# A change to a kernel

A Trainium2 kernel in Tile. Each change is traced through the code before it is run; then its result is given, and at the end why.

## The inputs

From the reference program:

~~~python
D_MODEL = 1024
BATCH = 1
SEQ = 512
DEPTH = 2
CHUNK = 64
Q_BLOCK = 128
N_MIXERS = 2
MEM_LEN = 256
MEM_WIDTH = D_MODEL // 4
MEM_HEADS = 4
MEM_HEAD_DIM = MEM_WIDTH // MEM_HEADS
TOKEN_WIDTH = D_MODEL - MEM_WIDTH
MIX_WIDTH = TOKEN_WIDTH + MEM_WIDTH
DIFF_HEAD_DIM = 64
DIFF_HEADS = TOKEN_WIDTH // (2 * DIFF_HEAD_DIM)
DIFF_PROJ = 3 * TOKEN_WIDTH + MEM_WIDTH
GLA_HEADS = 4
GLA_V_DIM = TOKEN_WIDTH // GLA_HEADS
GLA_K_DIM = GLA_V_DIM // 2
GLA_GATE_RANK = 16
GLA_GATE_TAU = 16.0
GLA_PROJ = 2 * GLA_HEADS * GLA_K_DIM + 2 * TOKEN_WIDTH + GLA_GATE_RANK + MEM_WIDTH
REL_BUCKETS = 32
REL_MAX_DIST = 128
D_FF = ((8 * D_MODEL // 3 + 127) // 128) * 128
CONV_WIDTH = 3
EPS = 1e-6
N_DIFF_LAYERS = (DEPTH + N_MIXERS - 1) // N_MIXERS
N_GLA_LAYERS = DEPTH // N_MIXERS
kernel_name = 'hybrid_diffattn_gla_memxattn_convffn'
_drawn_inputs = setup_inputs
def setup_inputs(seed: int = 0) -> dict:
    key = jax.random.key(seed)
    ks = jax.random.split(key, 21)
    f32 = jnp.float32
    def nrm(k, shape, scale):
        return jax.random.normal(k, shape, f32) * scale
    def gain(k, shape):
        return 1.0 + 0.05 * jax.random.normal(k, shape, f32)
    return {
        'x': nrm(ks[0], (BATCH, SEQ, D_MODEL), 1.0),
        'mem': nrm(ks[1], (BATCH, MEM_LEN, D_MODEL), 1.0),
        'rel_bias': nrm(ks[2], (REL_BUCKETS, DIFF_HEADS), 0.5),
        'attn_norm': gain(ks[3], (DEPTH, D_MODEL)),
        'ffn_norm': gain(ks[4], (DEPTH, D_MODEL)),
        'mem_norm': gain(ks[5], (DEPTH, D_MODEL)),
        'w_in_diff': nrm(ks[6], (N_DIFF_LAYERS, D_MODEL, DIFF_PROJ), D_MODEL ** -0.5),
        'diff_qk_norm': gain(ks[7], (N_DIFF_LAYERS, 2, DIFF_HEAD_DIM)),
        'diff_lambda': nrm(ks[8], (N_DIFF_LAYERS, 4, DIFF_HEAD_DIM), 0.1),
        'diff_out_norm': gain(ks[9], (N_DIFF_LAYERS, 2 * DIFF_HEAD_DIM)),
        'w_in_gla': nrm(ks[10], (N_GLA_LAYERS, D_MODEL, GLA_PROJ), D_MODEL ** -0.5),
        'gla_gate_w': nrm(ks[11], (N_GLA_LAYERS, GLA_GATE_RANK, GLA_HEADS * GLA_K_DIM), GLA_GATE_RANK ** -0.5),
        'gla_gate_b': nrm(ks[12], (N_GLA_LAYERS, GLA_HEADS * GLA_K_DIM), 0.1),
        'gla_out_norm': gain(ks[13], (N_GLA_LAYERS, GLA_V_DIM)),
        'w_mem_kv': nrm(ks[14], (DEPTH, D_MODEL, 2 * MEM_WIDTH), D_MODEL ** -0.5),
        'mem_qk_norm': gain(ks[15], (DEPTH, 2, MEM_HEAD_DIM)),
        'w_out': nrm(ks[16], (DEPTH, MIX_WIDTH, D_MODEL), MIX_WIDTH ** -0.5),
        'w_up': nrm(ks[17], (DEPTH, D_MODEL, 2 * D_FF), D_MODEL ** -0.5),
        'conv_w': nrm(ks[18], (DEPTH, CONV_WIDTH, 2 * D_FF), CONV_WIDTH ** -0.5),
        'conv_b': nrm(ks[19], (DEPTH, 2 * D_FF), 0.02),
        'w_down': nrm(ks[20], (DEPTH, D_FF, D_MODEL), D_FF ** -0.5),
    }
def setup_inputs(seed=0):
    import zlib
    import numpy as np
    out = dict(_drawn_inputs(seed))
    spreads = {}
    factors = {'mem_norm': 8.0,
     'gla_gate_b': 3.493,
     'gla_out_norm': 12.316,
     'mem_qk_norm': 8.0,
     'conv_b': 2.956}
    for name, (base, spread) in spreads.items():
        noise = np.random.default_rng([zlib.crc32(name.encode()), seed]).standard_normal(out[name].shape)
        drawn = base * np.exp(spread * noise) if base else spread * noise
        out[name] = __import__('jax').numpy.asarray(drawn.astype(out[name].dtype))
    for name, factor in factors.items():
        out[name] = (out[name] * factor).astype(out[name].dtype)
    return out
~~~

## The kernel

This version passes the check below.

~~~python
import math
from bisect import bisect
from collections import deque
from contextlib import ExitStack
from itertools import cycle
import concourse.bass as bass
import concourse.tile as tile
from concourse import mybir
from concourse._compat import with_exitstack
F32 = mybir.dt.float32
F32R = mybir.dt.float32r
I32 = mybir.dt.int32
AF = mybir.ActivationFunctionType
ALU = mybir.AluOpType
AX = mybir.AxisListType
PSUM = bass.MemoryType.PSUM
DRAM = bass.MemoryType.DRAM
D = 1024
S = 512
KT = D // 128
NB = S // 128
MEM = 256
DFF = 2816
NJ = 2 * DFF // 128
EPS = 1e-6
LAM_INIT = 0.8 - 0.6 * math.exp(-0.3 * 0)
WTILE = 1024
HALVES = (6, 5)
XS = 36
WB = 5
STEPS, FILL = (14, 20, 26), (2.9, 1.2, 0.8, 1.3)
K8 = tuple(range(KT))
C4 = tuple(range(4))
PASS = ([[(c, (0, 1, 2)) for c in C4], [(c, (3, 6, 7, 4, 5)) for c in C4]],
        [[(c, (0, 1, 2, 6, 7)) for c in (0, 1, 2)] + [(3, (0, 1, 2))],
         [(c, (3, 4, 5)) for c in (0, 1, 2)] + [(3, (6, 7, 3, 4, 5))]])
def _pieces():
    plan = []
    def piece(key, name, i, ks, *ranges):
        plan.append((key, name, i, ks, ranges))
    for l in range(2):
        if l == 0:
            w = "w_in_diff"
            piece(("qk", 0), w, 0, K8, (0, 256), (768, 1024))
            piece(("vm", 0), w, 0, K8, (1536, 1792), (2304, 2560))
            piece(("qk", 1), w, 0, K8, (256, 512), (1024, 1280))
            piece(("kv", 0), "w_mem_kv", 0, K8, (0, 512))
            piece(("v", 1), w, 0, K8, (1792, 2304))
            piece(("qk", 2), w, 0, K8, (512, 768), (1280, 1536))
            piece(("kv", 1), "w_mem_kv", 1, K8, (0, 512))
        else:
            w = "w_in_gla"
            piece(("gm", 1), w, 0, K8, (2304, 2576))
            for c in range(5):
                piece(("g", c), w, 0, K8, (512 * c, min(512 * c + 512, 2304)))
        for i, part in enumerate(PASS[l]):
            for c, ks in part:
                piece(("o", l, i, c), "w_out", l, ks, (256 * c, 256 * c + 256))
        base = 0
        for nq in HALVES:
            for q in range(base, base + nq):
                piece(("ua", l, q), "w_up", l, K8, (256 * q, 256 * q + 256))
                piece(("ug", l, q), "w_up", l, K8, (DFF + 256 * q, DFF + 256 * q + 256))
            for c in range(4):
                piece(("dn", l, base, c), "w_down", l, tuple(range(2 * base, 2 * base + 2 * nq)),
                      (256 * c, 256 * c + 256))
            base += nq
    return plan
def _blocks():
    out = []
    for key, name, i, ks, ranges in _pieces():
        w = sum(b - a for a, b in ranges)
        step = WTILE // w
        out.append([(name, i, ks[j:j + step], ranges, w) for j in range(0, len(ks), step)])
    return out
class Filler:
    def __init__(self):
        self.q = deque()
        self.credit = 0.0
    def add(self, cost, fn):
        self.q.append((cost, fn))
    def mark(self, name):
        self.q.append((0.0, name))
    def _pop(self):
        cost, fn = self.q.popleft()
        if isinstance(fn, str):
            return fn
        fn()
        self.credit -= cost
        return None
    def fill(self, us):
        self.credit = min(self.credit, 0.0) + us
        while self.q and (self.credit > 0 or isinstance(self.q[0][1], str)):
            self._pop()
    def need(self, name):
        if any(fn == name for _, fn in self.q):
            credit = self.credit
            while self._pop() != name:
                pass
            self.credit = credit
    def flush(self):
        while self.q:
            self._pop()
        self.credit = 0.0
@with_exitstack
def trunk(ctx, tc, head_d, x_t, mem_t, wpack, cols_a_d, cols_d, conv_d, gate_d, rel_bias, diff_lambda, consts, onehot, out):
    nc = tc.nc
    mm = nc.tensor.matmul
    V, A, G = nc.vector, nc.scalar, nc.gpsimd
    perm = ctx.enter_context(tc.tile_pool(name="perm", bufs=1))
    xs = ctx.enter_context(tc.tile_pool(name="xs", bufs=1))
    wp = ctx.enter_context(tc.tile_pool(name="wp", bufs=2))
    cp = ctx.enter_context(tc.tile_pool(name="cp", bufs=4))
    ps = ctx.enter_context(tc.tile_pool(name="ps", bufs=2, space=PSUM))
    dr = ctx.enter_context(tc.tile_pool(name="dr", bufs=1, space=DRAM))
    ctx.enter_context(tc.manual_schedule(engines={mybir.EngineType.PE}))
    def bank(tag):
        return ps.tile([128, 512], F32, name=f"ps_{tag}", tag=tag)
    def xtile():
        return xs.tile([128, S], F32, name="xt", tag="xs", bufs=XS)
    def split_tiles(pool=None, tag="xs", bufs=XS):
        pool = pool or xs
        return (pool.tile([128, S], F32R, name=tag + "h", tag=tag, bufs=bufs),
                pool.tile([128, S], F32R, name=tag + "l", tag=tag, bufs=bufs))
    def small(name, bufs=None):
        return cp.tile([128, 16], F32, name=name, tag=name, bufs=bufs)
    def blk(b, w=128):
        return slice(w * b, w * b + w)
    C = perm.tile([128, 768], F32, name="C")
    ident, U, BEU = C[:, 0:128], C[:, 128:256], C[:, 256:384]
    MP, MF = C[:, 384:512].bitcast(I32), C[:, 512:640].bitcast(I32)
    ones = C[:, 640:768]
    eps = perm.tile([128, 1], F32, name="eps")
    V.memset(eps, EPS)
    def transpose(dst, src):
        n = src.shape[0]
        nc.tensor.transpose(dst, src, ident[:n, :n])
    def tables(name):
        tc.keep_in_program_order(A.preload_act_table_set(name))
    def newton(v, y, t):
        V.tensor_mul(t, y, y)
        V.scalar_tensor_tensor(t, t, -0.5, v, op0=ALU.mult, op1=ALU.mult)
        V.scalar_tensor_tensor(y, t, 1.5, y, op0=ALU.add, op1=ALU.mult)
    def rsqrt(src, n, inv, on_dve=False, y=None):
        v, t = small("rs_v")[:, :n], small("rs_t")[:, :n]
        y = small("rs_y")[:, :n] if y is None else y
        V.tensor_scalar(v, src, inv, EPS, op0=ALU.mult, op1=ALU.add)
        if on_dve:
            V.tensor_scalar(t.bitcast(I32), v.bitcast(I32), 1, None, op0=ALU.logical_shift_right)
            V.tensor_scalar(y.bitcast(I32), t.bitcast(I32), -1.0, 1597463007.0, op0=ALU.mult, op1=ALU.add)
            newton(v, y, t)
            newton(v, y, t)
        else:
            A.activation(y, src, AF.Ln, scale=inv, bias=eps)
            A.activation(y, y, AF.Exp, scale=-0.5)
        newton(v, y, t)
        return y
    plan, blocks, made = _pieces(), _blocks(), []
    at = [0]
    def split_weights(c, raw, hi, lo, pin=False):
        ins = A.copy(hi[:, c], raw[:, c])
        if pin:
            tc.keep_in_program_order(ins)
        V.tensor_sub(lo[:, c], raw[:, c], hi[:, c].bitcast(F32))
    def raw_tile():
        return wp.tile([128, WTILE], F32, name="raw", tag="raw", bufs=3)
    def load_raw(raw, n):
        nc.sync.dma_start(raw[:, :n], wpack[at[0], :, :n])
        at[0] += 1
        return raw
    def make_piece(raws=None, between=None):
        parts = []
        for i, (_, _, kk, _, w) in enumerate(blocks[len(made)]):
            n = len(kk)
            raw = load_raw(raw_tile(), n * w) if raws is None else raws[i]
            hi, lo = (wp.tile([128, WTILE], F32R, name=t, tag=t, bufs=WB) for t in ("whi", "wlo"))
            if between is not None and i == 3:
                between()
            split_weights(slice(0, n * w), raw, hi, lo, len(made) == 2)
            parts += [(hi[:, blk(j, w)], lo[:, blk(j, w)]) for j in range(n)]
        made.append(parts)
    used = [0]
    def weights(key):
        i = used[0]
        assert plan[i][0] == key, (plan[i][0], key)
        while len(made) < min(i + 2, len(plan)):
            make_piece()
        used[0] += 1
        parts, made[i] = made[i], None
        return parts
    def split(hi, lo, src, gain):
        A.activation(hi, src, AF.Copy, scale=gain)
        V.scalar_tensor_tensor(lo, src, gain, hi.bitcast(F32), op0=ALU.mult, op1=ALU.subtract)
    F = Filler()
    def gemm(sh, sl, nb, key, w, evac, hook=None):
        got, open_ = [], {}
        def unit(b, k0, k1):
            if not got:
                got.extend(weights(key))
            if k0 == 0:
                open_[b] = bank("mm")[:, :w]
            p = open_[b]
            for k in range(k0, k1):
                hi, lo = got[k]
                mm(p, sh[k][:, blk(b)], hi, start=k == 0, stop=False)
                mm(p, sh[k][:, blk(b)], lo, start=False, stop=False)
                mm(p, sl[k][:, blk(b)], hi, start=False, stop=k == KT - 1)
            if k1 == KT:
                if hook is not None and b == 0:
                    hook()
                evac(b, open_.pop(b))
        for b in range(nb):
            for k in range(0, KT, 2):
                F.add(6 * w / 2370.0, lambda b=b, k=k: unit(b, k, k + 2))
    def product(p, parts, n, pairs, ids=None):
        ids = range(len(parts)) if ids is None else ids
        first, last = (ids[0], ids[-1]) if len(ids) == len(parts) else (0, len(parts) - 1)
        for i in ids:
            (hi, lo), (bh, bl) = parts[i], pairs[i]
            mm(p, hi[:, blk(n)], bh, start=i == first, stop=False)
            mm(p, hi[:, blk(n)], bl, start=False, stop=False)
            mm(p, lo[:, blk(n)], bh, start=False, stop=i == last)
    xT = [None] * KT
    xh, xl = [None] * KT, [None] * KT
    xres = dr.tile([KT, 128, S], F32, name="xres")
    bias_d = dr.tile([6, 640], F32, name="bias_d")
    cols_a = perm.tile([128, 32], F32, name="cols_a")
    cols = perm.tile([128, 26], F32, name="cols")
    cv = [perm.tile([128, 4, NJ], F32, name=f"cv{l}") for l in range(2)]
    gw = perm.tile([96, 384], F32, name="gw")
    nlam = perm.tile([128, 1], F32, name="nlam")
    kmT = [perm.tile([128, 2, MEM], F32, name=f"kmT{l}") for l in range(2)]
    vm = [perm.tile([128, 2, MEM], F32, name=f"vm{l}") for l in range(2)]
    r_x = perm.tile([128, 3, 4], F32, name="r_x")
    r_mem = perm.tile([128, 2], F32, name="r_mem")
    def col(i, t=cols):
        return t[:, i:i + 1]
    c_attn = lambda l, k: col(8 * l + k, cols_a)
    c_mem = lambda l, k: col(16 + 8 * l + k, cols_a)
    c_ffn = lambda l, k: col(8 * l + k)
    c_dq, c_dk = col(16), col(17)
    c_mq = lambda l: col(18 + 2 * l)
    c_mk = lambda l: col(19 + 2 * l)
    c_do = col(22)
    c_go = lambda t: col(23 + t)
    def group_norm(pool, y, nb, ng, d, on_dve=False):
        ss = small("ss")
        for b in range(0, nb, 2):
            sq = xtile()[:, :2 * ng * d]
            A.activation(sq, y[:, b:b + 2].rearrange("p b n -> p (b n)"), AF.Square)
            V.reduce_sum(ss[:, b * ng:(b + 2) * ng], sq.rearrange("p (g d) -> p g d", d=d), axis=AX.X)
        r = rsqrt(ss[:, :nb * ng], nb * ng, 1.0 / d, on_dve)
        yv = y.rearrange("p b (g d) -> p (b g) d", d=d)
        V.tensor_mul(yv, yv, r.unsqueeze(2).to_broadcast([128, nb * ng, d]))
    def bias_rows(rb, oh, bs):
        for c in (slice(0, 512), slice(512, 640)):
            n = c.stop - c.start
            p = bank("lg")
            mm(p[:6, :n], rb, oh[:, c], start=True, stop=True)
            V.tensor_copy(bs[c.start // 512], p[:6, :n])
    def lam(lv, lp):
        l2 = small("l2")[:, :2]
        lv4 = lv.rearrange("p (a c b) -> p a c b", a=2, c=2)
        V.tensor_mul(lp, lv4[:, :, 0], lv4[:, :, 1])
        V.reduce_sum(l2, lp, axis=AX.X)
        A.activation(l2, l2, AF.Exp)
        V.scalar_tensor_tensor(nlam, l2[:, 1:2], -LAM_INIT, l2[:, 0:1], op0=ALU.add, op1=ALU.subtract)
    tables("natural_log_exp_and_others")
    memT = [xtile() for _ in range(4)]
    first = [bank("mm"), bank("mm"), bank("sm"), bank("sm")]
    def squares(src, acc):
        sq = xtile()
        A.activation(sq, src, AF.Square)
        if acc[0] is not None:
            V.tensor_add(sq, sq, acc[0])
        acc[0] = sq
    def token_rsqrt(tag, sq, nb, y, on_dve=False):
        p = bank(tag)
        for b in range(nb):
            mm(p[:, b:b + 1], sq[:, blk(b)], ones[:, 0:1], start=True, stop=True)
        return rsqrt(p[:, :nb], nb, 1.0 / D, on_dve, y=y)
    def small_vectors():
        for c in (c_dq, c_mq(0), c_mq(1)):
            V.tensor_scalar_mul(c, c, 0.125)
        V.tensor_scalar_mul(c_do, c_do, 1.0 - LAM_INIT)
        for t in range(3):
            V.tensor_scalar_mul(c_go(t), c_go(t), 0.5)
        lam(lv, xtile()[:, 0:128].rearrange("p (a b) -> p a b", a=2))
    E = mybir.EngineType
    load = nc.sync.dma_start
    with tc.tile_pool(name="ini", bufs=1) as ip, tc.manual_schedule(engines={E.Activation, E.DVE, E.Pool, E.SP}):
        idle = ip.tile([128, 512], F32, name="idle")
        rb = ip.tile([32, 6], F32, name="rb")
        oh = ip.tile([32, 640], F32, name="oh")
        bs = xtile()[:6], xtile()[:6, :128]
        lv = xtile()[:, :256]
        G.memset(idle, 0.0)
        p = bank("tp")
        for n in (512, 320):
            mm(p[:, :n], idle[:, 0:128], idle[:, :n], start=True, stop=True)
        raws = [ip.tile([128, WTILE], F32, name=f"raw{i}") for i in range(4)]
        A.dma_start(raws[0][:, blk(0, S)], wpack[0, :, blk(0, S)])
        head = ip.tile([128, 32 + S], F32, name="head")
        for c in (slice(0, 32 + S // 2), slice(32 + S // 2, 32 + S)):
            load(head[:, c], head_d[:, c])
        xT[0] = head[:, 32:]
        for k in range(1, KT):
            xT[k] = xtile()
            load(xT[k], x_t[k])
            load(raws[k // 2][:, blk(k % 2, S)], wpack[k // 2, :, blk(k % 2, S)])
        load(cols_a, cols_a_d)
        at[0] = 4
        load(C[:, 640:768], consts[:, 640:768])
        load(rb, rel_bias)
        load(oh, onehot)
        second = [load_raw(raw_tile(), WTILE) for _ in range(3)]
        load(cols, cols_d)
        load(lv, diff_lambda[0].rearrange("a b -> (a b)").partition_broadcast(128))
        parts, acc, split_w = [], [None], [None]
        made.append(parts)
        def operands(k):
            if k % 2 == 0:
                split_w[0] = [wp.tile([128, WTILE], F32R, name=n, tag=n, bufs=WB) for n in ("whi", "wlo")]
            c = blk(k % 2, S)
            hi, lo = split_w[0]
            xh[k], xl[k] = split_tiles()
            if k == 0:
                V.tensor_copy(hi[:, c], raws[0][:, c])
                V.tensor_sub(lo[:, c], raws[0][:, c], hi[:, c].bitcast(F32))
                for t in (blk(0, S // 2), blk(1, S // 2)):
                    split(xh[0][:, t], xl[0][:, t], xT[0][:, t], col(0, head))
            else:
                split(xh[k], xl[k], xT[k], col(k, head))
                split_weights(c, raws[k // 2], hi, lo)
            parts.append((hi[:, c], lo[:, c]))
            squares(xT[k], acc)
        operands(0)
        for k in range(KT):
            if k + 1 < KT:
                operands(k + 1)
            if k == 0:
                second.append(load_raw(raws[0], WTILE))
            if k == 4:
                bias_rows(rb, oh, bs)
            if k == KT - 2:
                make_piece(second, lambda: token_rsqrt("lg", acc[0], NB, r_x[:, 0]))
                weights(("qk", 0))
                small_vectors()
                for c in range(2):
                    load(bias_d[:, 512 * c:min(512 * c + 512, 640)], bs[c])
            hi, lo = parts[k]
            terms = (xh[k], hi), (xh[k], lo), (xl[k], hi)
            todo = [(b, i) for b in range(NB) for i in range(3)]
            for b, i in sorted(todo, key=lambda bi: bi[1]) if k == 0 else todo:
                xp, w = terms[i]
                mm(first[b], xp[:, blk(b)], w, start=k == 0 and i == 0, stop=k == KT - 1 and i == 2)
    load(C[:, 0:640], consts[:, 0:640])
    for i in range(4):
        load(memT[i], mem_t[i])
    for l in range(2):
        load(cv[l].rearrange("p a b -> p (a b)"), conv_d[l])
    G.memset(gw, 0.0)
    for b in range(3):
        load(gw[32 * b:32 * b + 17], gate_d)
    mem_acc = [None]
    def mem_squares():
        for i in range(4):
            squares(memT[i], mem_acc)
        sq = mem_acc[0]
        V.tensor_add(sq[:, 0:256], sq[:, 0:256], sq[:, 256:512])
    def mem_kv(l):
        hs, ls = [None] * KT, [None] * KT
        km = [None]
        def operands():
            if l == 0:
                mem_squares()
            km[0] = xtile().rearrange("p (b n) -> p b n", b=2)
            for k in range(KT):
                if k % 2 == 0:
                    mh, ml = split_tiles()
                c = blk(k % 2, 256)
                hs[k], ls[k] = mh[:, c], ml[:, c]
                split(hs[k], ls[k], memT[k // 2][:, c], c_mem(l, k))
        def ev(b, p):
            A.activation(km[0][:, b], p[:, :256], AF.Copy, scale=r_mem[:, b:b + 1])
            A.activation(vm[l][:, b], p[:, 256:], AF.Copy, scale=r_mem[:, b:b + 1])
        def keys():
            F.need(f"kv{l}")
            p = bank("lg")
            for hp in range(2):
                for b in range(2):
                    transpose(p[:, 256 * hp + 128 * b:256 * hp + 128 * b + 128], km[0][:, b, blk(hp)])
            A.activation(kmT[l].rearrange("p a b -> p (a b)"), p, AF.Copy, scale=c_mk(l))
        gemm(hs, ls, 2, ("kv", l), 512, ev,
             (lambda: token_rsqrt("lg", mem_acc[0], 2, r_mem)) if l == 0 else None)
        F.add(0.0, lambda: group_norm(None, km[0], 2, 4, 64))
        F.mark(f"kv{l}")
        return operands, keys
    class MemAttn:
        def __init__(self, pool, l, qm, mix, on_dve):
            self.pool, self.l, self.qm, self.mix, self.on_dve = pool, l, qm, mix, on_dve
            self.live = {}
        def norm(self):
            group_norm(self.pool, self.qm, NB, 4, 64, self.on_dve)
        def queries(self):
            self.qT = [xtile() for _ in range(2)]
            for hp in range(2):
                p = bank("tp")
                for b in range(NB):
                    transpose(p[:, blk(b)], self.qm[:, b, blk(hp)])
                A.activation(self.qT[hp], p, AF.Copy, scale=c_mq(self.l))
        def logits(self, b):
            sm, rc = small("smm")[:, :4], small("rcm")[:, :4]
            pl = bank("lg"), bank("lg")
            for hp in range(2):
                for j in range(2):
                    hh = blk(j, 64)
                    mm(pl[j][:, blk(hp, 256)], self.qT[hp][hh, blk(b)], kmT[self.l][hh, hp], start=True, stop=True)
            for j in range(2):
                nm = small("nmm")
                V.tensor_reduce(nm[:, :2], pl[j].rearrange("p (a b) -> p a b", a=2), axis=AX.X, op=ALU.max,
                                negate=True)
                pe = xtile()
                for hp in range(2):
                    A.activation(pe[:, blk(hp, 256)], pl[j][:, blk(hp, 256)], AF.Exp, bias=nm[:, hp:hp + 1],
                                 accum_out=sm[:, 2 * j + hp:2 * j + hp + 1])
                V.reciprocal(rc[:, blk(j, 2)], sm[:, blk(j, 2)])
                pv = pe.rearrange("p (a b) -> p a b", a=2)
                V.tensor_mul(pv, pv, rc[:, blk(j, 2)].unsqueeze(2).to_broadcast([128, 2, 256]))
                self.live[2 * b + j] = pe
        def turn(self, u):
            pe = self.live[u]
            pt = bank("tp")
            for t in range(4):
                transpose(pt[:, blk(t)], pe[:, blk(t)])
            pT = xtile()
            (V.tensor_copy if self.l or u % 2 == 0 else A.copy)(pT, pt)
            self.live[u] = pT
        def values(self, b):
            if b == 0:
                for hp in range(2):
                    self.mix[6 + hp] = split_tiles()
            pT = self.live.pop(2 * b), self.live.pop(2 * b + 1)
            po = bank("sm")
            for hp in range(2):
                for kb in range(2):
                    for j in range(2):
                        mm(po[blk(j, 64), blk(hp)], vm[self.l][:, kb, blk(2 * hp + j, 64)],
                           pT[j][:, blk(2 * hp + kb)], start=kb == 0, stop=kb == 1)
            for hp in range(2):
                mh, ml = self.mix[6 + hp]
                split(mh[:, blk(b)], ml[:, blk(b)], po[:, blk(hp)], 1.0)
    def diff_layer(pool, mix, acc):
        r = r_x[:, 0]
        qm = pool.tile([128, NB, MEM], F32, name="qm", bufs=1)
        v0 = pool.tile([128, NB, 256], F32, name="v0", bufs=1)
        v12 = pool.tile([128, NB, 512], F32, name="v12", bufs=1)
        vs = [v0, v12[:, :, 0:256], v12[:, :, 256:512]]
        qk = {}
        def halves(d0, d1):
            def ev(b, p):
                A.activation(d0[:, b], p[:, :256], AF.Copy, scale=r[:, b:b + 1])
                A.activation(d1[:, b], p[:, 256:], AF.Copy, scale=r[:, b:b + 1])
            return ev
        def project_qk(pr):
            qk[pr] = (pool.tile([128, NB, 256], F32, name="qs", bufs=1),
                      pool.tile([128, NB, 256], F32, name="ks", bufs=1))
            gemm(xh, xl, NB, ("qk", pr), 512, halves(*qk[pr]))
            F.mark(f"qk{pr}")
        heads = {}
        def norms(pr, i):
            F.need(f"qk{pr}")
            group_norm(pool, qk[pr][i], NB, 4, 64)
        def prepare(h):
            pr, j = divmod(h, 2)
            t2 = []
            for src, g, nm in zip(qk[pr], (c_dq, c_dk), ("qT", "kT")):
                dst = pool.tile([128, S], F32, name=nm, bufs=3)
                p = bank("tp")
                for b in range(NB):
                    transpose(p[:, blk(b)], src[:, b, blk(j)])
                A.activation(dst, p, AF.Copy, scale=g)
                t2.append(dst)
            sm = cp.tile([128, 16], F32, name="smd", tag="smd")
            heads[h] = dict(q=t2[0], k=t2[1], s2=sm.rearrange("p (m b) -> p m b", b=8),
                            nm=small("nmd"), rc=small("rcd"), v=vs[pr], j=j)
        live = {}
        def logits(u):
            h, i = divmod(u, 4)
            H = heads[h]
            nk = 128 * (i + 1)
            s2, nm, rc = H["s2"], H["nm"], H["rc"]
            if i == 0:
                bt = H["bt"] = pool.tile([128, S], F32, name="bt", bufs=2)
                src = bass.AP(tensor=bias_d.tensor, offset=bias_d[h].offset + 1, ap=[[1, 128], [1, 512]])
                nc.sync.dma_start(bt, src)
                G.memset(bt[0:64, 0:64], -1e30)
            e = []
            pls = bank("lg"), bank("lg")
            cuts = (0, nk) if i == 0 else (0, nk // 2, nk)
            for k0, k1 in zip(cuts, cuts[1:]):
                for m in range(2):
                    hh = blk(m, 64)
                    mm(pls[m][:, k0:k1], H["q"][hh, blk(i)], H["k"][hh, k0:k1], start=True, stop=True)
            for m in range(2):
                pl = pls[m]
                em = xtile()
                n1 = nm[:, 2 * i + m:2 * i + m + 1]
                V.tensor_tensor_reduce(
                    out=em[:, :nk], in0=pl[:, :nk], in1=H["bt"][:, 127 + 128 * i::-1], scale=-1.0,
                    scalar=1e38, op0=ALU.add, op1=ALU.min, accum_out=n1)
                A.activation(em[:, :nk], em[:, :nk], AF.Exp, scale=-1.0, bias=n1,
                             accum_out=s2[:, m, i:i + 1])
                e.append(em)
            V.reciprocal(rc[:, 2 * i:2 * i + 1], s2[:, 1, i:i + 1])
            V.tensor_scalar(rc[:, 2 * i + 1:2 * i + 2], rc[:, 2 * i:2 * i + 1],
                            s2[:, 0, i:i + 1], nlam, op0=ALU.mult, op1=ALU.mult)
            V.scalar_tensor_tensor(e[1][:, :nk], e[1][:, :nk], rc[:, 2 * i + 1:2 * i + 2],
                                   e[0][:, :nk], op0=ALU.mult, op1=ALU.add)
            live[u] = e[1]
        def turn(u):
            i = u % 4
            nk = 128 * (i + 1)
            pt = bank("tp")
            for kb in range(i + 1):
                transpose(pt[:, blk(kb)], live[u][:, blk(kb)])
            wT = xtile()
            A.copy(wT[:, :nk], pt[:, :nk])
            live[u] = wT
        def values(u):
            h, i = divmod(u, 4)
            H = heads[h]
            if i == 0:
                F.need(f"v{h // 2}")
                H["po"] = bank("sm")
            po, wT = H["po"], live.pop(u)
            for kb in range(i + 1):
                mm(po[:, blk(i)], wT[:, blk(kb)], H["v"][:, kb, blk(H["j"])], start=kb == 0, stop=kb == i)
            if i == 3:
                rs, ss, sq = small("rs0")[:, :NB], small("ss")[:, :NB], xtile()
                V.reciprocal(rs, H["s2"][:, 0, :NB])
                for b in range(NB):
                    A.activation(sq[:, blk(b)], po[:, blk(b)], AF.Square, scale=rs[:, b:b + 1],
                                 accum_out=ss[:, b:b + 1])
                V.tensor_mul(rs, rs, rsqrt(ss, NB, 1.0 / 128))
                o = H["o"] = pool.tile([128, NB, 128], F32, name="o", bufs=2)
                V.tensor_mul(o, po.rearrange("p (b d) -> p b d", d=128),
                             rs.unsqueeze(2).to_broadcast([128, NB, 128]))
        def finish(h):
            p = bank("tp")
            for b in range(NB):
                transpose(p[:, blk(b)], heads[h]["o"][:, b])
            mh, ml = split_tiles()
            split(mh, ml, p, c_do)
            mix[h] = (mh, ml)
        qk[0] = (pool.tile([128, NB, 256], F32, name="qs", bufs=1),
                 pool.tile([128, NB, 256], F32, name="ks", bufs=1))
        ev = halves(*qk[0])
        for b in range(NB):
            ev(b, first[b])
        norms(0, 0)
        norms(0, 1)
        gemm(xh, xl, NB, ("vm", 0), 512, halves(v0, qm))
        F.mark("v0")
        F.fill(10.0)
        prepare(0)
        F.fill(1.2)
        prepare(1)
        ma = MemAttn(pool, 0, qm, mix, False)
        M0 = 10
        for t in range(28):
            if t == 0:
                project_qk(1)
                ops0, keys0 = mem_kv(0)
                gemm(xh, xl, NB, ("v", 1), 512, lambda b, p: A.activation(
                    v12[:, b], p, AF.Copy, scale=r[:, b:b + 1]))
                F.mark("v1")
                project_qk(2)
            if t == 2:
                ops0()
                ma.norm()
            if t == 12:
                ops1, keys1 = mem_kv(1)
                ops1()
            if t == 22:
                keys1()
            if t == 16:
                load_x(x_t)
                out_proj(0, mix, 0, None)
            if t == 26:
                rest = out_proj(0, mix, 1, acc, 5)
            f = FILL[bisect(STEPS, t)]
            m = t - M0
            if t < 24:
                logits(t)
            if 0 <= t - 2 < 24:
                values(t - 2)
            F.fill(f)
            if t in (5, 6, 13, 14):
                norms((t + 3) // 8, (t + 3) % 8)
            if t == 9:
                keys0()
            if 0 <= t - 1 < 24:
                turn(t - 1)
            if 1 <= m < 9:
                ma.turn(m - 1)
            if m in (3, 5, 7, 9):
                ma.values(m // 2 - 1)
            if m in (0, 2, 4, 6):
                ma.logits(m // 2)
            if t == 27:
                F.flush()
            F.fill(f)
            if t == 4:
                ma.queries()
            if t in (7, 8, 15, 16):
                prepare(2 * (t // 7) + (t + 1) % 8)
            if t % 4 == 3 and t >= 7:
                finish(t // 4 - 1)
        rest()
        F.flush()
    def gla_layer(pool, mix, acc):
        r = r_x[:, 2]
        qm = pool.tile([128, NB, MEM], F32, name="qm", bufs=1)
        q = pool.tile([128, NB, 384], F32, name="q", bufs=1)
        k = pool.tile([128, NB, 384], F32, name="k", bufs=1)
        v = pool.tile([128, NB, 768], F32, name="gv", bufs=1)
        rr = pool.tile([128, NB, 768], F32, name="rr", bufs=1)
        gl = pool.tile([128, NB, 16], F32, name="gl", bufs=1)
        gl3, gw3 = split_tiles()
        gl3, gw3 = gl3[:96], gw3[:96, :384]
        rq, rh = small("rq"), small("rh")
        def scales():
            token_rsqrt("sm", acc[0], NB, r_x[:, 2], True)
            V.tensor_scalar_mul(rq[:, :NB], r, 96.0 ** -0.5)
            V.tensor_scalar_mul(rh[:, :NB], r, 0.5)
        def copy(dst, src, b, sc=r):
            A.activation(dst, src, AF.Copy, scale=sc[:, b:b + 1])
        def ev_gl(b, p):
            copy(gl[:, b], p[:, :16], b)
            copy(qm[:, b], p[:, 16:], b)
        def ev_r(b, p, off, w):
            th = xtile()[:, :w]
            d = rr[:, b, off:off + w]
            A.activation(th, p, AF.Tanh, scale=rh[:, b:b + 1])
            copy(d, p, b)
            V.scalar_tensor_tensor(d, th, 1.0, d, op0=ALU.add, op1=ALU.mult)
        def ev0(b, p):
            copy(q[:, b], p[:, :384], b, rq)
            copy(k[:, b, :128], p[:, 384:], b)
        def ev1(b, p):
            copy(k[:, b, 128:], p[:, :256], b)
            copy(v[:, b, :256], p[:, 256:], b)
        gemm(xh, xl, NB, ("gm", 1), 272, ev_gl, scales)
        F.flush()
        gemm(xh, xl, NB, ("g", 0), 512, ev0)
        gemm(xh, xl, NB, ("g", 1), 512, ev1)
        F.mark("qk")
        gemm(xh, xl, NB, ("g", 2), 512, lambda b, p: copy(v[:, b, 256:], p, b))
        F.mark("v")
        gemm(xh, xl, NB, ("g", 3), 512, lambda b, p: ev_r(b, p, 0, 512))
        F.mark("r0")
        gemm(xh, xl, NB, ("g", 4), 256, lambda b, p: ev_r(b, p, 512, 256))
        F.mark("r1")
        ma = MemAttn(pool, 1, qm, mix, True)
        G.memset(gl3.bitcast(F32), 1.0)
        G.memset(gl3[32:64].bitcast(F32), 0.0)
        A.copy(gw3, gw)
        V.tensor_sub(gw3[64:96], gw[64:96], gw3[64:96].bitcast(F32))
        F.fill(1.0)
        p = bank("tp")
        for b in range(NB):
            transpose(p[:16, blk(b)], gl[:, b])
        A.copy(gl3[0:16], p[:16])
        A.copy(gl3[64:80], p[:16])
        V.tensor_sub(gl3[32:48], p[:16], gl3[0:16].bitcast(F32))
        ma.norm()
        F.fill(2.0)
        keep = xtile()[:96]
        G.memset(keep, 1.0)
        G.memset(keep.rearrange("p (c n) -> p c n", n=64)[:, :, 0:1], 0.0)
        sums = []
        for h in range(4):
            pz = bank(("lg", "sm")[h % 2])
            mm(pz[:96], gw3[:, blk(h, 96)], gl3, start=True, stop=True)
            t, la = xtile()[:96], xtile()[:96]
            A.activation(t, pz[:96], AF.Abs)
            A.activation(t, t, AF.Exp, scale=-1.0)
            A.activation(t, t, AF.Ln, bias=1.0)
            V.scalar_tensor_tensor(la, pz[:96], 0.0, t, op0=ALU.min, op1=ALU.subtract)
            sums.append(pool.tile([96, S], F32, name=f"gs{h}", bufs=1))
            V.tensor_tensor_scan(sums[h], keep, la, 0.0, op0=ALU.mult, op1=ALU.add)
            F.fill(1.5)
            if h == 1:
                ma.queries()
        tables("exp_and_others")
        F.fill(2.5)
        for t in range(6):
            if 0 < t < 5:
                ma.turn(2 * t - 2)
                ma.turn(2 * t - 1)
            if t > 1:
                ma.values(t - 2)
            if t < 4:
                ma.logits(t)
            F.fill(4.0)
        egs = [xtile()[:96] for _ in range(2)]
        ie, ed, qi, ke, ki = (xtile()[:96] for _ in range(5))
        s = xtile()
        G.memset(s, 0.0)
        sv = s.rearrange("p (b n) -> p b n", b=NB)
        kd, o_, qx, e2 = {}, {}, {}, {}
        def decays(h):
            g, eg = sums[h], egs[h % 2]
            ends = small("hb")[:96, :8].rearrange("p (b c) -> p b c", b=NB)
            e2[h] = small("e2")[:96, :NB]
            g4 = g.rearrange("p (b c n) -> p b c n", b=NB, c=2)
            V.tensor_copy(ends[:, :, 1:2], g4[:, :, 1, 63:64])
            V.tensor_add(ends[:, :, 0:1], g4[:, :, 0, 63:64], g4[:, :, 1, 63:64])
            V.tensor_sub(ed.rearrange("p (c n) -> p c n", n=64),
                         ends.rearrange("p b c -> p (b c)").unsqueeze(2).to_broadcast([96, 8, 64]),
                         g.rearrange("p (c n) -> p c n", n=64))
            A.activation(eg, g, AF.Exp, scale=1.0 / 16)
            A.activation(ie, g, AF.Exp, scale=-1.0 / 16)
            A.activation(ed, ed, AF.Exp, scale=1.0 / 16)
            A.activation(e2[h], ends[:, :, 0], AF.Exp, scale=1.0 / 16)
        def products(h):
            eg = egs[h % 2].rearrange("p (b c n) -> p b c n", b=NB, c=2)
            hs = blk(h, 96)
            pq, pk = bank("tp"), bank("tp")
            for b in range(NB):
                transpose(pq[:96, blk(b)], q[:, b, hs])
            for b in range(NB):
                transpose(pk[:96, blk(b)], k[:, b, hs])
            x = qx[h] = pool.tile([96, NB, 192], F32, name="qx", bufs=2)
            x = x.rearrange("p b (c n) -> p b c n", n=64)
            V.tensor_mul(qi, pq[:96], ie)
            V.tensor_mul(x[:, :, 0:3:2], pq[:96].rearrange("p (b c n) -> p b c n", b=NB, c=2), eg)
            V.tensor_mul(ke, pk[:96], egs[h % 2])
            V.tensor_mul(ki, pk[:96], ie)
            V.tensor_mul(x[:, :, 1], x[:, :, 2], eg[:, :, 0, 63:64].to_broadcast([96, NB, 64]))
            V.tensor_mul(ed, pk[:96], ed)
        def scores(h):
            pp = bank("lg")
            for b in range(NB):
                mm(pp[:, blk(b)], ke[:, blk(b)], qi[:, blk(b)], start=True, stop=True)
            V.copy_predicated(sv, MF.unsqueeze(1).to_broadcast([128, NB, 128]),
                              pp.rearrange("p (b n) -> p b n", b=NB))
        def past_scores(h, b2):
            pp = bank("lg")
            for b in (2 * b2, 2 * b2 + 1):
                mm(pp[:, blk(b % 2, 192)], ki[:, blk(b)], qx[h][:, b], start=True, stop=True)
            pv = pp[:, :384].rearrange("p (b c n) -> p b c n", b=2, c=3)
            V.copy_predicated(
                sv[:, 2 * b2:2 * b2 + 2].rearrange("p b (c n) -> p b c n", c=2),
                MP.rearrange("p (c n) -> p c n", c=2).unsqueeze(1).to_broadcast([128, 2, 2, 64]), pv[:, :, 0:3:2])
            A.copy(sv[0:64, 2 * b2:2 * b2 + 2, 64:128], pv[0:64, :, 1])
        def turn_keys(h):
            pt = bank("tp")
            for b in range(3):
                transpose(pt[:, blk(b, 96)], ed[:, blk(b)])
            kd[h] = pool.tile([128, 3, 96], F32, name="kd", bufs=1)
            A.copy(kd[h].rearrange("p b d -> p (b d)"), pt[:, :288])
        state = {}
        def states(h, b2):
            if h:
                F.need("v")
            p = bank("lg")
            bs = (0, 1) if b2 == 0 else (2,)
            for b in bs:
                mm(p[:96, blk(b % 2, 192)], kd[h][:, b], v[:, b, blk(h, 192)], start=True, stop=True)
            for b in bs:
                sl = p[:96, blk(b % 2, 192)]
                sn = pool.tile([96, 192], F32, name="st", bufs=4)
                if b == 0:
                    V.tensor_copy(sn, sl)
                else:
                    V.scalar_tensor_tensor(sn, state[b - 1], e2[h][:, b:b + 1], sl, op0=ALU.mult, op1=ALU.add)
                state[b] = sn
        def outputs(h, b2):
            hv = blk(h, 192)
            if b2 == 0:
                o_[h] = pool.tile([128, NB, 192], F32, name="go", bufs=2)
            po = bank("sm")
            for b in (2 * b2, 2 * b2 + 1):
                oc = blk(b % 2, 192)
                mm(po[:, oc], s[:, blk(b)], v[:, b, hv], start=True, stop=b == 0)
                if b:
                    mm(po[:, oc], qx[h][:, b, 0:128], state[b - 1], start=False, stop=True)
            A.copy(o_[h][:, 2 * b2:2 * b2 + 2].rearrange("p b d -> p (b d)"), po[:, :384])
        def gate(pair):
            F.need(f"r{pair}")
            for h in (2 * pair, 2 * pair + 1):
                V.tensor_mul(rr[:, :, blk(h, 192)], rr[:, :, blk(h, 192)], o_[h])
        def finish(pair):
            for t in range(3 * pair, 3 * pair + 3):
                p = bank("tp")
                for b in range(NB):
                    transpose(p[:, blk(b)], rr[:, b, blk(t)])
                mh, ml = split_tiles()
                split(mh, ml, p, c_go(t % 3))
                mix[t] = (mh, ml)
                F.fill(1.2)
        decays(0)
        F.need("qk")
        F.fill(2.5)
        products(0)
        F.fill(2.5)
        f = 3.6
        for h in range(4):
            scores(h)
            past_scores(h, 0)
            F.fill(f)
            past_scores(h, 1)
            turn_keys(h)
            if h < 3:
                decays(h + 1)
            F.fill(f)
            states(h, 0)
            states(h, 1)
            if h < 3:
                products(h + 1)
            F.fill(f)
            if h == 2:
                gate(0)
            outputs(h, 0)
            outputs(h, 1)
            group_norm(pool, o_[h], NB, 1, 192, True)
            F.fill(f)
            if h == 2:
                finish(0)
                load_x(xres)
                out_proj(1, mix, 0, None)
        gate(1)
        F.fill(8.0)
        finish(1)
        F.flush()
    def load_x(src):
        for k in range(KT):
            xT[k] = xtile()
            nc.sync.dma_start(xT[k], src[k])
    def update(n, p, gain, acc):
        V.tensor_add(xT[n], xT[n], p)
        if gain is None:
            return
        xh[n], xl[n] = split_tiles()
        split(xh[n], xl[n], xT[n], gain(n))
        squares(xT[n], acc)
    def out_proj(l, mix, part, acc, late=None):
        got, kk = {}, dict(PASS[l][part])
        turns = cycle(("mm", "mm", "sm", "sm") if late is not None else ("mm", "sm") if acc else ("mm",))
        def unit(n, i):
            c, ks = n // 2, kk[n // 2]
            if i == 0:
                if c not in got:
                    got[c] = weights(("o", l, part, c))
                got["p", n] = bank(next(turns))
            p = got["p", n]
            product(p, got[c], n % 2, [mix[k] for k in ks], (i,))
            if i == len(ks) - 1:
                update(n, p, None if acc is None else (lambda k: c_ffn(l, k)), acc)
        def give(units):
            for u in units:
                F.add(0.65, lambda u=u: unit(*u))
        units = [(2 * c + n, i) for c, ks in PASS[l][part] for n in range(2) for i in range(len(ks))]
        if late is None:
            return give(units)
        early = [u for u in units if u[0] < 4 and kk[u[0] // 2][u[1]] != late]
        give([u for u in early if u[0] < 3])
        return lambda: give([u for u in early if u[0] == 3] + [u for u in units if u not in early])
    def ffn(pool, l, acc):
        rB = pool.tile([128, S], F32, name="rB", bufs=1)
        us = [pool.tile([128, S + 2], F32, name=f"u{i}", bufs=1) for i in range(4)]
        for u in us:
            G.memset(u[:, 0:2], 0.0)
        nu = [0]
        def up(parts, n):
            i = nu[0]
            nu[0] += 1
            p = bank("mm" if i % 4 < 2 else "sm")
            product(p, parts, n, list(zip(xh, xl)))
            return p, us[i % 4]
        def conv(p, u, j):
            V.tensor_mul(u[:, 2:], p, rB)
            c = pool.tile([128, S], F32, name="cvo", bufs=6)
            A.activation(c, u[:, 2:], AF.Identity, scale=cv[l][:, 2, j:j + 1], bias=cv[l][:, 3, j:j + 1])
            V.scalar_tensor_tensor(c, u[:, 1:S + 1], cv[l][:, 1, j:j + 1], c, op0=ALU.mult, op1=ALU.add)
            V.scalar_tensor_tensor(c, u[:, 0:S], cv[l][:, 0, j:j + 1], c, op0=ALU.mult, op1=ALU.add)
            return c
        def row_scales(sq):
            p = bank("tp")
            mm(p, ones, sq, start=True, stop=True)
            v, t = xtile(), xtile()
            A.activation(rB, p, AF.Ln, scale=1.0 / D, bias=eps)
            V.tensor_scalar(v, p, 1.0 / D, EPS, op0=ALU.mult, op1=ALU.add)
            A.activation(rB, rB, AF.Exp, scale=-0.5)
            newton(v, rB, t)
        base = 0
        for half, nq in enumerate(HALVES):
            mids = []
            for q in range(base, base + nq):
                wa = weights(("ua", l, q))
                wg = None
                for n in range(2):
                    ua = up(wa, n)
                    wg = wg or weights(("ug", l, q))
                    if q == 0 and n == 0:
                        row_scales(acc[0])
                    ug = up(wg, n)
                    ca = conv(*ua, 2 * q + n)
                    cg = conv(*ug, 22 + 2 * q + n)
                    A.activation(cg, cg, AF.Silu)
                    V.tensor_mul(ca, ca, cg)
                    mh, ml = split_tiles() if len(mids) < 5 else split_tiles(pool, "mid", 18)
                    A.copy(mh, ca)
                    V.tensor_sub(ml, ca, mh.bitcast(F32))
                    mids.append((mh, ml))
            last = half == 1
            if last and l == 0:
                tables("natural_log_exp_and_others")
            acc2 = [None]
            for c in range(4):
                pn = bank("lg"), bank("tp")
                parts = weights(("dn", l, base, c))
                for n in range(2):
                    product(pn[n], parts, n, mids)
                for n in range(2):
                    update(2 * c + n, pn[n], (lambda k: c_attn(1, k)) if last and l == 0 else None, acc2)
                    if last and l == 0:
                        nc.sync.dma_start(xres[2 * c + n], xT[2 * c + n])
                    if last and l == 1:
                        nc.sync.dma_start(out[2 * c + n], xT[2 * c + n])
            base += nq
        return acc2
    acc = None
    for l in range(2):
        with tc.tile_pool(name=f"at{l}", bufs=2) as pool:
            mix = [None] * 8
            sums, acc = acc, [None]
            if l == 0:
                diff_layer(pool, mix, acc)
            else:
                gla_layer(pool, mix, sums)
                out_proj(1, mix, len(PASS[1]) - 1, acc)
                F.flush()
        with tc.tile_pool(name=f"ff{l}", bufs=2) as pool:
            acc = ffn(pool, l, acc)
def _constants():
    import numpy as np
    i = np.arange(128)
    same = (i[:, None] // 64) == (i[None, :] // 64)
    le = i[:, None] <= i[None, :]
    c = np.zeros((128, 768), np.float32)
    c[:, 0:128] = np.eye(128)
    c[:, 128:256] = same & le
    c[:, 256:384] = same & ~le
    c[:, 384:512] = same & le
    c[:, 512:640] = same & ~le
    c[:, 640:768] = 1.0
    rel = np.arange(640) - 511
    n = np.abs(rel)
    large = 8 + sum((n >= t).astype(np.int64) for t in (12, 16, 23, 32, 46, 64, 91))
    bucket = np.where(n < 8, n, large) + np.where(rel > 0, 16, 0)
    onehot = (np.arange(32)[:, None] == bucket[None, :]).astype(np.float32)
    return c, np.ascontiguousarray(onehot[:, ::-1])
def kernel(**inputs):
    import numpy as np
    import concourse.bacc as _bacc
    import concourse.tile as _tile
    from concourse.bass_utils import run_bass_kernel_spmd as _run
    nc = _bacc.Bacc("TRN2", target_bir_lowering=False, num_devices=1)
    arrays, args = {}, []
    c, onehot = _constants()
    f = {n: np.asarray(a) for n, a in inputs.items()}
    def wide(a, n):
        return a.reshape(n, 128).T
    blocks = [b for piece in _blocks() for b in piece]
    wpack = np.zeros((len(blocks), 128, WTILE), np.float32)
    for i, (name, l, ks, ranges, w) in enumerate(blocks):
        t = f[name][l].reshape(-1, 128, f[name].shape[-1])[list(ks)]
        t = np.concatenate([t[:, :, a:b] for a, b in ranges], axis=-1)
        wpack[i, :, :len(ks) * w] = t.transpose(1, 0, 2).reshape(128, -1)
    go = f["gla_out_norm"][0]
    two = lambda a: np.concatenate([a, a], axis=-1).reshape(-1, 128).T
    cols_a = np.concatenate([wide(f["attn_norm"], 16), wide(f["mem_norm"], 16)], axis=1)
    layouts = {
        "head": np.concatenate([cols_a, f["x"][0].T[:128]], axis=1),
        "x_t": f["x"][0].T.reshape(KT, 128, S),
        "mem_t": f["mem"][0].T.reshape(4, 2, 128, MEM).transpose(0, 2, 1, 3).reshape(4, 128, 2 * MEM),
        "wpack": wpack,
        "cols_a": cols_a,
        "cols": np.concatenate([
            wide(f["ffn_norm"], 16), two(f["diff_qk_norm"][0]), two(f["mem_qk_norm"].reshape(4, 64)),
            wide(f["diff_out_norm"], 1), wide(np.concatenate([go, go]), 3)], axis=1),
        "conv": np.stack([np.concatenate([wide(f["conv_w"][l], 132), wide(f["conv_b"][l], 44)], axis=1)
                          for l in range(2)]),
        "gate": np.concatenate([f["gla_gate_w"][0], f["gla_gate_b"]], axis=0),
        "rel_bias": f["rel_bias"],
        "diff_lambda": f["diff_lambda"],
        "consts": c,
        "onehot": onehot,
    }
    for name, a in layouts.items():
        a = np.ascontiguousarray(a)
        arrays[f"in_{name}_dram"] = a
        args.append(nc.dram_tensor(f"in_{name}_dram", a.shape, mybir.dt.from_np(a.dtype),
                                   kind="ExternalInput").ap())
    args.append(nc.dram_tensor("out_0_dram", (KT, 128, S), F32, kind="ExternalOutput").ap())
    with _tile.TileContext(nc) as tc:
        trunk(tc, *args)
    r = _run(nc, [arrays], core_ids=[0])
    return np.ascontiguousarray(r.results[0]["out_0_dram"].reshape(D, S).T).reshape(1, S, D)
~~~

## The check

Each version is built for the chip and then run in the instruction-level simulator with its race detector on. The run must end, and the outputs must be finite and agree with the reference within bounds. A version can fail by a data race, a semaphore race, a deadlock, NaN or inf, wrong values, a read of memory that it has not written, or a refusal by the build. The simulator fills memory that was never written with NaN and refuses most reads of bytes that still belong to an earlier tile. Tile gives a tile its slot at its first write; tiles of one tag take their slots in the order in which the code first writes them, while other ready work may be reordered; a deadlock over slots is found when the kernel is built.

## Change 1, to the kernel above

~~~diff
--- before.py
+++ after.py
@@ -28,7 +28,7 @@
 HALVES = (6, 5)
 XS = 36
 WB = 5
-STEPS, FILL = (14, 20, 26), (2.9, 1.2, 0.8, 1.3)
+STEPS, FILL = (8, 14, 20, 26), (3.2, 2.5, 1.2, 0.8, 1.3)
 K8 = tuple(range(KT))
 C4 = tuple(range(4))
 PASS = ([[(c, (0, 1, 2)) for c in C4], [(c, (3, 6, 7, 4, 5)) for c in C4]],
@@ -441,7 +441,7 @@
                 for hp in range(2):
                     self.mix[6 + hp] = split_tiles()
             pT = self.live.pop(2 * b), self.live.pop(2 * b + 1)
-            po = bank("sm")
+            po = bank("sm" if self.l else "tp")
             for hp in range(2):
                 for kb in range(2):
                     for j in range(2):
@@ -567,7 +567,7 @@
         F.fill(1.2)
         prepare(1)
         ma = MemAttn(pool, 0, qm, mix, False)
-        M0 = 10
+        M0 = 8
         for t in range(28):
             if t == 0:
                 project_qk(1)
@@ -598,8 +598,6 @@
             F.fill(f)
             if t in (5, 6, 13, 14):
                 norms((t + 3) // 8, (t + 3) % 8)
-            if t == 9:
-                keys0()
             if 0 <= t - 1 < 24:
                 turn(t - 1)
             if 1 <= m < 9:
@@ -613,6 +611,8 @@
             F.fill(f)
             if t == 4:
                 ma.queries()
+            if t == 7:
+                keys0()
             if t in (7, 8, 15, 16):
                 prepare(2 * (t // 7) + (t + 1) % 8)
             if t % 4 == 3 and t >= 7:
~~~

### Trace

1. The hunks, in order.
 - `STEPS`/`FILL` get a fifth interval. `bisect` gives 3.2 for t 0..7, 2.5 for 8..13, 1.2 for 14..19, 0.8 for 20..25 and 1.3 after.
 - `MemAttn.values` takes `po` from tag `tp` in layer 0 instead of `sm`.
 - `M0` goes from 10 to 8, so memory attention runs two steps earlier.
 - `keys0()` moves from t=9 to the end of t=7.

2. Indexing. The largest `bisect` result is 4 and `FILL` has five entries, so this closes.

3. Bank `tp`. The four tags with `bufs=2` make 8 banks. `values` writes `po` and `split` reads it out at once, so `po` never spans another step. The start/stop groups are unchanged. Closed by `split(mh[:, blk(b)], ml[:, blk(b)], po[:, blk(hp)], 1.0)`.

4. Is `kmT[0]` written before its first read? `keys0` runs at t=7 and `logits(0)` at m=0, t=8. `ma.queries()` runs at t=4, after `norm` at t=2. Turns 0 and 1 are at t=9 and 10, and `values(0)` is at t=11. This order holds.

5. Does the filler outrun `ops0` or `prepare(3)`? One 512-wide unit costs 6*512/2370 = 1.296. Credit before the loop is 11.2, and 24.0 by the end of t=1, inside qk1 (units 17..32), so `ops0` at t=2 is in time. The queue holds vm0 16, qk1 16, kv0 8, v1 16 (56 in total), then qk2 16. At the end of t=9 credit is 11.2+51.2+10 = 72.4, or 56 units. The first qk2 evacuation (unit 60) comes in t=10, after `prepare(3)` at t=8. No reuse problem on `qs`.

6. How far is qk2 at t=12? Full credit through t=12 is 87.4, which makes 68 units, or 12 of qk2: b=0, 1 and 2. None of b=3 has run, even after the second fill of t=12. No `F.need` popped extra units: v0, qk1, kv0 and v1 were already complete. Every `xh[k]`, `xl[k]` is still to be read by b=3, so all 16 tiles stay live. They are finished only by `norms(2, 0)` at t=13.

7. Does tag `xs` (36 slots) hold at t=12? Entering `ops1()`, the long-lived tiles are:
 - `xh`/`xl`: 16.
 - mix[0] and mix[1] (`finish` at t=7 and t=11): 4.
 - mix[6] and mix[7], first written by `values(0)`, now at t=11: 4.
 - `qT`, read until `logits(3)` at t=14: 2.
 - the pT of unit 2, turned at t=11 and read by `values(1)` at t=13: 1.

 That is 27. `memT` adds 4. `live[11]`, `wT` of 10 and pe of unit 3 add 3 more, but those can be freed by PE work at t=12 (`turn(11)`, `values(10)`, `ma.turn(3)`), whose transposes need only `tp` banks.

8. `ops1` writes four `split_tiles()` pairs, 8 tiles, and each `memT` frees after its pair. From 31 live: 33 then 32, 34 then 33, 35 then 34, 36 then 35. It just fits, ending at 27+8 = 35. `km[0]` of layer 1 has no slot, since its first write is in a later evacuation.

9. `logits(12)` follows with two `em = xtile()`. The first takes slot 36. The second needs a 37th, and first writes within the tag keep code order. Both ems are read by the closing `scalar_tensor_tensor`, so the first cannot leave.

10. Can PE free a slot? PE is under `manual_schedule`. After `ma.turn(3)` comes `ma.logits(2)`, needing two `lg` banks. `logits(12)` holds both; only `pls[0]` is drained, because `pls[1]` is drained by the write of the second em. PE stops at the second `lg` bank. Behind it are `values(1)` (frees the pT), `logits(3)` (frees `qT`) and the b=3 units of qk2 (free `xh`/`xl`). The mix tiles wait for `out_proj`, added later still. No other engine can release any of the 35, and the kv1 units that read the `ops1` tiles are later in the queue too. The cycle is closed.

11. Does the same count condemn the old version? With `M0 = 10`, mix[6] and mix[7] are first written at t=13. At the same point the count is 16+8+4+2+1 = 31, plus two ems, 33. It fits, so the four early mix tiles make the difference.

12. Weighing. Fill indices, key order and the `tp` bank close. The slot cycle rests on counts of one tag with code-order first writes and fixed PE order, so rescheduling other engines does not open it. The forecast is a slot deadlock found at build, around t=12 of the diff layer, before any value is computed.

Verdict before the run: it deadlocks (chance of passing: 6 in 100).

### Result

The version deadlocked.

~~~text
DeadlockException: Deadlock detected!
Tile whi_1448 (needed by I-1450, InstTensorCopy from kernel.py::161) is waiting for a slot of tag 'whi' (without tag= or offset=, a tile's tag is its name) of pool 'wp' (bufs=5); all of that tag's slots are held by whi_1105, whi_1111, whi_1117, whi_1123, whi_1442.
Tile raw_1822 (needed by I-1823, InstDMACopy from kernel.py::168) is waiting for a slot of tag 'raw' (without tag= or offset=, a tile's tag is its name) of pool 'wp' (bufs=3); all of that tag's slots are held by raw_1446, raw_1452, raw_1458.
Tile bt_2254 (needed by I-2255, InstDMACopy from kernel.py::496) is waiting for a slot of tag 'bt' (without tag= or offset=, a tile's tag is its name) of pool 'at0' (bufs=2); all of that tag's slots are held by bt_1633, bt_2015.
Tile xt_1643 (needed by I-1644, InstCustomDveAnt from kernel.py::509) is waiting for a slot of tag 'xs' of pool 'xs' (bufs=36); all of that tag's slots are held by xsh_1259, xsh_1568, xsh_1570, xsh_158, xsh_1604, xsh_1609, xsh_1615, xsh_1621, xsh_1627, xsh_168, xsh_192, xsh_213, xsh_236, xsh_257, xsh_286, xsh_307, xsl_1260, xsl_1569, xsl_1571, xsl_159, xsl_1605, xsl_1610, xsl_1616, xsl_1622, xsl_1628, xsl_169, xsl_193, xsl_214, xsl_237, xsl_258, xsl_287, xsl_308, xt_1566, xt_1640, xt_946, xt_947.
Tile ps_lg_1682 (needed by I-1684, InstMatmult from kernel.py::418) is waiting for a slot of tag 'lg' of pool 'ps' (bufs=2); all of that tag's slots are held by ps_lg_1637, ps_lg_1681.
If the tiles on a line above must be live at the same time, raise bufs= for their tag or give some of them another tag.
  line 1009, in kernel: with _tile.TileContext(nc) as tc:
~~~

## Trying a fix

Steps 7 to 10 found it: `xt_1643` is the second em of `logits(12)`; the held list holds 32 split tiles, `xt_946`/`xt_947` (`qT`), `xt_1566` (pT) and `xt_1640`. `ps_lg_1682` stops PE. `ops1` must follow the last qk2 reads, popped at t=13.

~~~diff
--- before.py
+++ after.py
@@ -580,5 +580,5 @@
                 ops0()
                 ma.norm()
-            if t == 12:
+            if t == 14:
                 ops1, keys1 = mem_kv(1)
                 ops1()
~~~

Keeping `memT` instead of the eight operand tiles leaves 31 plus freeable tiles. Tag `xs` still peaks at exactly 36, after `pe` 4 and 5. At t=13 `values(11)` and the b=3 units of qk2 then free slots without needing the new ems. From t=14 `xh` and `xl` are free, and `load_x` at t=16 reaches about 33. The later kv1 units still precede `keys1`. The exact fit is the main risk. Chance of passing: 87 in 100.

The patched version passed the check.

The patched version passed the check and was not run on a chip, so the count of 36 was enough. The patch cures the fault for the check and keeps every line of change 1. It prepares the kv1 operands two steps later than the kernel did before change 1, so the second fill of t=13 has no kv1 unit to take. "`ops1` must follow the last qk2 reads" is too strong: a larger `XS` could supply the slots too, space permitting, which is untried.

## Why change 1 failed

The rule is in the code and the stated slot order: `XS = 36`, first writes of tag `xs` keep code order, and PE keeps its own under `manual_schedule`. Before change 1, `M0 = 10` protected these lines: mix[6] and mix[7] were first written at t=13, after the ems of `logits(12)`, which left three slots over at the second `em`, not counting the short-lived tiles that PE could still free.

On a chip. The build stops while the instructions are being ordered, so no program exists and nothing reaches a chip.

The trace in hindsight. The forecast was right. Steps 7 to 10 decided it and hold. Recounting the filler gives 56 units by the end of t=9 and 68 through t=12, so b=3 of qk2 is still open, and the older version's 33 also holds. The `whi`, `raw` and `bt` waits were not forecast; they are likely consequences, and all were gone in the patched version, which changed only the step of `ops1` and its kv1 units. No second fault showed.

To carry over. When a change starts work earlier in a software pipeline, count the live tiles of each shared tag at the new peak, and check whether the fixed PE order puts every release behind the allocation that lacks a slot.
